# A change to a kernel

A Trainium2 kernel in Tile. Each change is traced through the code before it is run; then its result is given, and at the end why.

## The inputs

From the reference program:

~~~python
D_MODEL = 1024
BATCH = 1
SEQ = 256
DEPTH = 2
CHUNK = 64
Q_BLOCK = 128
N_MIXERS = 2
EPS = 1e-6
MLA_HEADS = 16
MLA_NOPE = 64
MLA_ROPE = 32
MLA_V = 64
MLA_Q_LORA = 384
MLA_KV_LORA = 256
MLA_IN = MLA_Q_LORA + MLA_KV_LORA + MLA_ROPE
ROPE_THETA = 10000.0
SSM_EXPAND = 2
D_INNER = SSM_EXPAND * D_MODEL
SSM_HEADDIM = 64
SSM_HEADS = D_INNER // SSM_HEADDIM
SSM_GROUPS = 4
SSM_HPG = SSM_HEADS // SSM_GROUPS
SSM_STATE = 128
SSM_CONV = 4
SSM_CHUNK = CHUNK
CONV_DIM = D_INNER + 2 * SSM_GROUPS * SSM_STATE
SSM_IN = D_INNER + CONV_DIM + SSM_HEADS
D_FF = 2816
N_EXPERTS = 8
TOP_K = 2
D_EXPERT = 2816
kernel_name = "hybrid_mla_mamba2_moe_adaln_stream"
~~~

The reference program's inputs, by name, type and shape:

~~~text
x: float32 [1, 256, 1024]
c: float32 [1, 1024]
positions: int32 [1, 256]
ada_w: float32 [2, 1024, 6144]
ada_b: float32 [2, 6144]
norm_g: float32 [2, 2, 1024]
mla_w_in: float32 [1, 1024, 672]
mla_q_norm: float32 [1, 384]
mla_kv_norm: float32 [1, 256]
mla_w_uq: float32 [1, 384, 1536]
mla_w_ukv: float32 [1, 256, 2048]
mla_w_out: float32 [1, 1024, 1024]
ssm_w_in: float32 [1, 1024, 5152]
ssm_conv_w: float32 [1, 4, 3072]
ssm_conv_b: float32 [1, 3072]
ssm_dt_bias: float32 [1, 32]
ssm_a_log: float32 [1, 32]
ssm_d: float32 [1, 32]
ssm_norm: float32 [1, 2048]
ssm_w_out: float32 [1, 2048, 1024]
ffn_w_gate: float32 [1, 1024, 2816]
ffn_w_up: float32 [1, 1024, 2816]
ffn_w_down: float32 [1, 2816, 1024]
moe_w_router: float32 [1, 1024, 8]
moe_w_gate: float32 [1, 8, 1024, 2816]
moe_w_up: float32 [1, 8, 1024, 2816]
moe_w_down: float32 [1, 8, 2816, 1024]
final_norm: float32 [1024]
~~~

## The kernel

This version passes the check below. Parts that the changes do not touch are left out, as marked.

~~~python
import math
from contextlib import ExitStack
import numpy as np
import concourse.bass as bass
import concourse.tile as tile
from concourse import mybir
from concourse.bass import ds
from concourse._compat import with_exitstack
F32 = mybir.dt.float32
F32R = mybir.dt.float32r
I32 = mybir.dt.int32
U32 = mybir.dt.uint32
AF = mybir.ActivationFunctionType
ALU = mybir.AluOpType
AX = mybir.AxisListType
PSUM = bass.MemoryType.PSUM
P = 128
S = 256
D = 1024
DC = D // P
EPS = 1e-6
NH, NOPE, ROPE, VD = 16, 64, 32, 64
QL, KVL = 384, 256
DFF = 2816
DI = 2048
SH, SHD, SG, SN = 32, 64, 4, 128
HPG = SH // SG
NE = 8
ATT_SCALE = (NOPE + ROPE) ** -0.5
NEG = -1.0e30
MAGIC = 12582912.0
C_ID, C_V, C_U, C_IOTA, C_ROT, C_FREQ = 0, 128, 256, 384, 513, 641
NCONST = 642
def const_array():
    a = np.zeros((P, NCONST), np.float32)
    k = np.arange(P)[:, None]
    j = np.arange(P)[None, :]
    a[:, C_ID:C_ID + P] = k == j
    a[:, C_V:C_V + P] = k > j
    a[:, C_U:C_U + P] = k <= j
    a[:, C_IOTA:C_IOTA + P + 1] = np.arange(P + 1)
    freq = (10000.0 ** (-np.arange(0, ROPE, 2) / ROPE)).astype(np.float32)
    a[:, C_FREQ] = freq[np.arange(P) % 16]
    rot = np.arange(P) ^ 16
    a[rot, C_ROT + np.arange(P)] = np.where(np.arange(P) % 32 < 16, -1.0, 1.0)
    return a
def rows(ap, n, off=0):
    return bass.AP(tensor=ap.tensor, offset=ap.offset + off, ap=[[P, n], [1, P]])
def bcast(ap, n, off=0, parts=P):
    return bass.AP(tensor=ap.tensor, offset=ap.offset + off, ap=[[0, parts], [1, n]])
@with_exitstack
def body(ctx: ExitStack, tc, x, c, positions, ada_w, ada_b, norm_g,
         mla_w_in, mla_q_norm, mla_kv_norm, mla_w_uq, mla_w_ukv, mla_w_out,
         ssm_w_in, ssm_conv_w, ssm_conv_b, ssm_dt_bias, ssm_a_log, ssm_d, ssm_norm, ssm_w_out,
         ffn_w_gate, ffn_w_up, ffn_w_down,
         moe_w_router, moe_w_gate, moe_w_up, moe_w_down, final_norm, consts, out,
         dbg=None, stop=None):
    nc = tc.nc
    V, A, PE, G, SP = nc.vector, nc.scalar, nc.tensor, nc.gpsimd, nc.sync
    def mark(name, ap):
        if dbg is not None and name in dbg:
            SP.dma_start(dbg[name], ap)
    per = ctx.enter_context(tc.tile_pool(name="per", bufs=1, side="left"))
    rawp = ctx.enter_context(tc.tile_pool(name="rawp", bufs=8, side="left"))
    hlp = ctx.enter_context(tc.tile_pool(name="hlp", bufs=4, side="left"))
    xctx = ctx.enter_context(ExitStack())
    px = xctx.enter_context(tc.tile_pool(name="px", bufs=1, side="right"))
    dctx = ctx.enter_context(ExitStack())
    pd = dctx.enter_context(tc.tile_pool(name="pd", bufs=1, side="right"))
    nrm = dctx.enter_context(tc.tile_pool(name="nrm", bufs=2, side="right"))
    def scoped(ectx, name, bufs=1, side="right"):
        return ectx.enter_context(tc.tile_pool(name=name, bufs=bufs, side=side, reuse_waits="tile"))
    banks = {}
    def psum(ectx, **tags):
        pool = ectx.enter_context(tc.tile_pool(name="ps" + "_".join(tags), bufs=1, space=PSUM, reuse_waits="tile"))
        banks.clear()
        banks.update({t: (pool, t, n) for t, n in tags.items()})
    def pt(tag):
        pool, tag, n = banks[tag]
        return pool.tile([P, 512], F32, tag=tag, name=tag, bufs=n)
    def raw(n):
        t = rawp.tile([P, 2048], F32, tag="raw", name="raw")
        return t[:, :n]
    def load(ap, k):
        n = ap.shape[1]
        t = raw(k * n).rearrange("p (k n) -> p k n", k=k)
        SP.dma_start(t, ap.rearrange("(k p) n -> p k n", p=P))
        return t
    def load8(ap):
        return [load(ap[h * 512:(h + 1) * 512, :], 4) for h in range(2)]
    def hilo(n):
        hi = hlp.tile([P, 1024], F32R, tag="whi", name="whi")
        lo = hlp.tile([P, 1024], F32R, tag="wlo", name="wlo")
        return hi[:, :n], lo[:, :n]
    def packed(src):
        k, h, n = src.shape[1:]
        t = hlp.tile([P, 1024], F32, tag="whi", name="wcp")[:, :k * h * n]
        A.copy(t.rearrange("p (k h n) -> p k h n", k=k, h=h), src)
        return t.rearrange("p (k m) -> p k m", k=k)
    def split(hi, lo, src):
        A.copy(hi, src)
        V.tensor_sub(lo, src, hi)
    def parts(w):
        k, n = w.shape[1], w.shape[2]
        step = min(k, 1024 // n)
        res = []
        for k0 in range(0, k, step):
            hi, lo = hilo(step * n)
            hi = hi.rearrange("p (k n) -> p k n", k=step)
            lo = lo.rearrange("p (k n) -> p k n", k=step)
            split(hi, lo, w[:, k0:k0 + step, :])
            res += [(hi[:, i, :], lo[:, i, :]) for i in range(step)]
        return res
    def unit8(w, c0, n):
        return parts(w[0][:, :, c0:c0 + n]) + parts(w[1][:, :, c0:c0 + n])
    def cols(ws, sl):
        return [(hi[:, sl], lo[:, sl]) for hi, lo in ws]
    pctx = ctx.enter_context(ExitStack())
    psum(pctx, mm=5, n=2, m=1)
    cT = pd.tile([P, DC], F32, name="cT")
    SP.dma_start(cT, c.rearrange("o (k p) -> p (o k)", p=P))
    cond = pd.tile([P, DC], F32, name="cond")
    A.activation(cond, cT, AF.Silu)
    ones = per.tile([P, P], F32, name="ones")
    g2row = per.tile([P, D], F32, name="g2row")
    V.memset(ones, 1.0)
    eps_t = per.tile([P, 1], F32, name="eps_t")
    V.memset(eps_t, EPS)
    few = per.tile([P, 2], F32, name="few")
    warm, halfpi = few[:, 0:1], few[:, 1:2]
    V.memset(halfpi, math.pi / 2)
    cst = per.tile([P, NCONST], F32, name="cst")
    ident = cst[:, C_ID:C_ID + P]
    vecs = pd.tile([P, 3, P], F32, name="vecs")
    vecT = pd.tile([P, 3, P], F32, name="vecT")
    mod = pd.tile([P, 2, 48], F32, name="mod")
    def vec_block(b, n):
        ps = pt("n")
        PE.transpose(ps[:, :n], vecs[:n, b, :], ident[:n, :n])
        V.tensor_copy(vecT[:, b, :n], ps[:, :n])
    def ada_load(i, u):
        return load8(ada_w[i, :, u * 512:(u + 1) * 512])
    def ada_sum(w, acc, soon=False):
        if soon:
            V.tensor_scalar(acc, w[0][:, 0, :], cond[:, 0:1], None, op0=ALU.mult)
        else:
            A.activation(acc, w[0][:, 0, :], AF.Copy, scale=cond[:, 0:1])
        for k in range(1, DC):
            V.scalar_tensor_tensor(acc, w[k // 4][:, k % 4, :], cond[:, k:k + 1], acc, op0=ALU.mult, op1=ALU.add)
    def ada_unit(i, u, w=None, soon=False):
        acc = nrm.tile([P, 512], F32, tag="acc", name="acc")
        ada_sum(ada_load(i, u) if w is None else w, acc, soon)
        ps = pt("m")
        for m in range(4):
            PE.transpose(ps[:, m * P:(m + 1) * P], acc[:, m * P:(m + 1) * P], ident)
        dst = mod[:, i, 4 * u:4 * u + 4]
        if soon:
            V.reduce_sum(dst, ps.rearrange("p (m k) -> p m k", m=4), axis=AX.X)
        else:
            for m in range(4):
                A.activation(acc[:, m * P:(m + 1) * P], ps[:, m * P:(m + 1) * P], AF.Copy,
                             accum_out=dst[:, m:m + 1])
        V.tensor_add(dst, dst, vecT[:, 0, 48 * i + 4 * u:48 * i + 4 * u + 4])
    gsc = pd.tile([P, 2, 2, DC], F32, name="gsc")
    def make_gsc(i, t, k0=0, k1=DC):
        sc = mod[:, i, 24 * t + 8 + k0:24 * t + 8 + k1]
        g = vecT[:, 0, 96 + 16 * i + 8 * t + k0:96 + 16 * i + 8 * t + k1]
        V.scalar_tensor_tensor(gsc[:, i, t, k0:k1], sc, 1.0, g, op0=ALU.add, op1=ALU.mult)
    hT_hi = pd.tile([P, DC, S], F32R, name="hT_hi")
    hT_lo = pd.tile([P, DC, S], F32R, name="hT_lo")
    def rstd_cols(ps, src, nch, scale, newton=False):
        acc = nrm.tile([P, S], F32, tag="ss", name="ss")
        A.activation(acc, src(0), AF.Square)
        sqs = [acc]
        for k in range(1, nch):
            sq = nrm.tile([P, S], F32, tag="sq", name="sq")
            A.activation(sq, src(k), AF.Square)
            if k == nch - 3 and not newton:
                A.activation(warm, sq[:, 0:1], AF.Sqrt)
            if k < nch - 2:
                V.tensor_add(acc, acc, sq)
            else:
                sqs.append(sq)
        for i, sq in enumerate(sqs):
            for j in range(2):
                PE.matmul(ps[:, S + j:S + j + 1], sq[:, j * P:(j + 1) * P], ones[:, 0:1],
                          start=(i == 0 and j == 0), stop=(i == len(sqs) - 1), skip_group_check=True)
        rt = nrm.tile([P, 6], F32, tag="r", name="r")
        r, ms, t = rt[:, 0:2], rt[:, 2:4], rt[:, 4:6]
        if newton:
            V.tensor_scalar(ms, ps[:, S:S + 2], scale, EPS, op0=ALU.mult, op1=ALU.add)
            V.tensor_scalar(t.bitcast(I32), ms.bitcast(I32), 1, None, op0=ALU.arith_shift_right)
            V.tensor_scalar(r.bitcast(I32), t.bitcast(I32), -1.0, float(0x5f3759df), op0=ALU.mult, op1=ALU.add)
            for _ in range(3):
                V.tensor_mul(t, r, r)
                V.scalar_tensor_tensor(t, t, -0.5, ms, op0=ALU.mult, op1=ALU.mult)
                V.scalar_tensor_tensor(r, t, 1.5, r, op0=ALU.add, op1=ALU.mult)
        else:
            A.activation(r, ps[:, S:S + 2], AF.Sqrt, bias=eps_t, scale=scale)
            V.reciprocal(r, r)
        return r
    def rstd_of(src, nch, scale, newton=False):
        ps = pt("n")
        r = rstd_cols(ps, src, nch, scale, newton)
        diag = nrm.tile([P, S], F32, tag="ss", name="diag")
        for j in range(2):
            V.tensor_scalar(diag[:, j * P:(j + 1) * P], ident, r[:, j:j + 1], None, op0=ALU.mult)
        PE.matmul(ps[:, :S], ones, diag, start=True, stop=True)
        return ps[:, :S]
    def x_rstd():
        return rstd_of(lambda k: xT[:, k, :], DC, 1.0 / D)
    def normmod(i, t, r=None, ks=range(DC), whole=None):
        r = x_rstd() if r is None else r
        for k in ks:
            g, sh = gsc[:, i, t, k:k + 1], mod[:, i, 24 * t + k:24 * t + k + 1]
            tt = nrm.tile([P, S], F32, tag="tt", name="tt")
            V.scalar_tensor_tensor(tt, xT[:, k, :], g, r, op0=ALU.mult, op1=ALU.mult)
            if whole is not None:
                A.activation(whole[:, k, :], tt, AF.Identity, bias=sh)
                continue
            a = A.activation(hT_hi[:, k, :], tt, AF.Identity, bias=sh)
            v = V.scalar_tensor_tensor(hT_lo[:, k, :], tt, sh, hT_hi[:, k, :], op0=ALU.add, op1=ALU.subtract)
        return None if whole is not None else (a, v)
    def behind(ectx, insts):
        for i in insts:
            ectx.enter_context(tc.issue_after(i.ins))
    def mm3(ps, pairs, first=True, last=True, skip=False):
        n = len(pairs)
        for i, ((whi, wlo), (ahi, alo)) in enumerate(pairs):
            PE.matmul(ps, whi, ahi, start=(first and i == 0), stop=False, skip_group_check=skip)
            PE.matmul(ps, whi, alo, start=False, stop=False, skip_group_check=skip)
            PE.matmul(ps, wlo, ahi, start=False, stop=(last and i == n - 1), skip_group_check=skip)
    def kouter(regions, act):
        n = len(act)
        for k in range(n):
            for ps, first, ws, sl in regions:
                mm3(ps, [((ws[k][0][:, sl], ws[k][1][:, sl]), act[k])], first=first and k == 0,
                    last=k == n - 1, skip=True)
    def halves(ps, ws):
        return [(ps[:, t * S:(t + 1) * S], t == 0, ws, slice(t * 128, (t + 1) * 128)) for t in range(2)]
    def resid(ps, k, i, t):
        V.scalar_tensor_tensor(xT[:, k, :], ps, mod[:, i, 24 * t + 16 + k:24 * t + 17 + k], xT[:, k, :],
                               op0=ALU.mult, op1=ALU.add)
    xT = px.tile([P, DC, S], F32, name="xT")
    act = [(hT_hi[:, k, :], hT_lo[:, k, :]) for k in range(DC)]
    with ExitStack() as lctx:
        mp = scoped(lctx, "mla")
        mctx = lctx.enter_context(ExitStack())
        mi = scoped(mctx, "mlap")
        hctx = lctx.enter_context(ExitStack())
        mh = scoped(hctx, "mlah")
        h32 = mh.tile([P, DC, S], F32, name="h32")
        def win_load(k0, n):
            return load(mla_w_in[0, k0 * P:(k0 + n) * P, :], n)
        aw = {0: ada_load(0, 0)}
        SP.dma_start(cst[:, 0:P], consts[:, 0:P])
        SP.dma_start(vecs[0:96, 0, :], rows(ada_b, 96))
        SP.dma_start(vecs[96:128, 0, :], rows(norm_g, 32))
        SP.dma_start(vecs[0:3, 2, :], rows(mla_q_norm, 3))
        SP.dma_start(vecs[3:5, 2, :], rows(mla_kv_norm, 2))
        SP.dma_start(vecs[5:21, 2, :], rows(ssm_norm, 16))
        x_in = load(x[0], 2)
        aw[2] = ada_load(0, 2)
        win = [win_load(0, 3)]
        aw[1] = ada_load(0, 1)
        aw[3] = ada_load(0, 3)
        win += [win_load(3, 3), win_load(6, 2)]
        pos_i = mi.tile([P, S], I32, tag="t2", name="pos_i", bufs=2)
        SP.dma_start(pos_i, bcast(positions, S))
        SP.dma_start(cst[:, P:], consts[:, P:])
        vec_block(0, 128)
        vec_block(2, 21)
        ada_unit(0, 0, aw[0], soon=True)
        for q in range(4):
            ps = pt("n")
            for i in range(4):
                cc, j = 2 * q + i // 2, i % 2
                PE.transpose(ps[:, i * P:(i + 1) * P], x_in[:, j, cc * P:(cc + 1) * P], ident)
            A.copy(xT[:, 2 * q:2 * q + 2, :], ps.rearrange("p (a s) -> p a s", a=2))
        r = x_rstd()
        ada_unit(0, 2, aw[2], soon=True)
        make_gsc(0, 0, 0, 4)
        normmod(0, 0, r, range(4), whole=h32)
        ps_kv, ps_rq, ps_q = pt("mm"), pt("mm"), pt("mm")
        kv = [(ps_kv[:, t * S:(t + 1) * S], t == 0, slice(QL + t * P, QL + (t + 1) * P)) for t in range(2)]
        rq = [(ps_rq[:, 0:S], True, slice(2 * P, 3 * P)),
              (ps_rq[:ROPE, S:2 * S], False, slice(QL + KVL, QL + KVL + ROPE))]
        qq = [(ps_q[:, t * S:(t + 1) * S], t == 0, slice(t * P, (t + 1) * P)) for t in range(2)]
        def win_mm(k, regions):
            for ps, first, sl in regions:
                PE.matmul(ps, win[k // 3][:, k % 3, sl], h32[:, k, :], start=first and k == 0, stop=k == DC - 1,
                          skip_group_check=True)
        for k in range(4):
            win_mm(k, kv + rq + qq)
        ada_unit(0, 1, aw[1], soon=True)
        ada_unit(0, 3, aw[3], soon=True)
        make_gsc(0, 0, 4, 8)
        normmod(0, 0, r, range(4, 8), whole=h32)
        mark("h", h32)
        qT = mp.tile([98, NH, S], F32, name="qT")
        kT = mp.tile([98, NH, S], F32, name="kT")
        G.memset(qT[96:98], 0.0)
        G.memset(qT[96:98, :, 128:192], 1.0)
        G.memset(qT[96:97, :, 128:192], 0.0)
        G.memset(qT[96:97, :, 0:64], 1.0)
# ... lines 306 to 309 left out
        pr = mh.tile([P, 5, S], F32, name="pr")
        def latent(k0, n, g0):
            r = rstd_of(lambda k: pr[:, k0 + k, :], n, 1.0 / (n * P))
            lat = mi.tile([P, n, S], F32, name=f"lat{k0}")
            for k in range(n):
                V.scalar_tensor_tensor(lat[:, k, :], pr[:, k0 + k, :], vecT[:, 2, g0 + k:g0 + k + 1], r,
                                       op0=ALU.mult, op1=ALU.mult)
            return lat
        def rope(src, n):
            tr = mi.tile([P, S], F32, tag="tr", name="tr", bufs=2)[:n]
            t1 = mi.tile([P, S], F32, tag="t1", name="t1", bufs=2)[:n]
            t2 = mi.tile([P, S], F32, tag="t2", name="t2", bufs=2)[:n]
            A.copy(tr, src)
            ps = pt("mm")
            PE.matmul(ps[:n, :S], cst[:n, C_ROT:C_ROT + n], tr, start=True, stop=True)
            V.tensor_mul(t1, tr, ct[:n, :])
            V.tensor_mul(t2, ps[:n, :S], st[:n, :])
            return t1, t2
        def mm32(ps, lhs, rhs, n):
            for k in range(n):
                PE.matmul(ps, lhs(k), rhs(k), start=(k == 0), stop=(k == n - 1))
        for k in range(4, 8):
            win_mm(k, kv)
        A.copy(pr[:, 3:5, :], ps_kv.rearrange("p (t s) -> p t s", t=2))
        ckv = latent(3, 2, 3)
        for reg in (qq, rq):
            for k in range(4, 8):
                win_mm(k, reg)
        A.copy(pr[:, 0:2, :], ps_q.rearrange("p (t s) -> p t s", t=2))
        A.copy(pr[:, 2, :], ps_rq[:, 0:S])
        cq = latent(0, 3, 0)
        ct = mp.tile([P, S], F32, name="ct")
        st = mp.tile([P, S], F32, name="st")
        ang = mi.tile([P, S], F32, tag="t1", name="ang", bufs=2)
        kk = mi.tile([P, S], F32, tag="tr", name="kk", bufs=2)
        V.tensor_copy(ang, pos_i)
        V.tensor_scalar(ang, ang, cst[:, C_FREQ:C_FREQ + 1], None, op0=ALU.mult)
        V.tensor_scalar(kk, ang, 1.0 / (2 * math.pi), None, op0=ALU.mult)
        V.tensor_scalar(kk, kk, MAGIC, None, op0=ALU.add)
        V.tensor_scalar(kk, kk, MAGIC, None, op0=ALU.subtract)
        pieces, rest = [], 2 * math.pi
        for bits in (5, 17, 26, None):
            v = rest if bits is None else math.floor(rest * 2 ** bits) / 2 ** bits
            pieces.append(v)
            rest -= v
        for v in pieces:
            V.scalar_tensor_tensor(ang, kk, -v, ang, op0=ALU.mult, op1=ALU.add)
        V.tensor_scalar(ang, ang, 3.1415925, -3.1415925, op0=ALU.min, op1=ALU.max)
        A.activation(st, ang, AF.Sin)
        V.scalar_tensor_tensor(kk, ang, -1.0, ang, op0=ALU.mult, op1=ALU.max)
        A.activation(ct, kk, AF.Sin, bias=halfpi, scale=-1.0)
        mark("ct", ct)
        mark("st", st)
        t1, t2 = rope(ps_rq[:ROPE, S:2 * S], ROPE)
        V.tensor_add(kT[64:96, 0, :], t1, t2)
        for h0, n in ((1, 1), (2, 2), (4, 4), (8, 8)):
            G.tensor_copy(kT[64:96, h0:h0 + n, :], kT[64:96, 0:n, :])
        v_sb = mp.tile([P, 2, NH * VD], F32, name="v_sb")
        wkv = [load(mla_w_ukv[0, k * P:(k + 1) * P, :], 1)[:, 0, :].rearrange("p (h n) -> p h n", h=NH)
               for k in range(2)]
        wk = [packed(wkv[k][:, :, 0:64].unsqueeze(1)) for k in range(2)]
        for t in range(8):
            ps = pt("mm")
            mm32(ps[:, :S], lambda k: wk[k][:, 0, t * P:(t + 1) * P], lambda k: ckv[:, k, :], 2)
            A.copy(kT[0:64, 2 * t, :], ps[0:64, :S])
            A.copy(kT[0:64, 2 * t + 1, :], ps[64:128, :S])
        for j in range(2):
            for nh in range(2):
                ps = pt("mm")
                mm32(ps, lambda k: ckv[:, k, j * P:(j + 1) * P], lambda k: wkv[k][:, 8 * nh:8 * nh + 8, 64:128], 2)
                V.tensor_copy(v_sb[:, j, nh * 512:(nh + 1) * 512], ps)
        hctx.close()
        pctx.close()
        psum(lctx, sc=2, tp=2, o=1, mm=2, m=1)
        mw = scoped(lctx, "mlaw", 2)
        wo = []
        def queries(b):
            w = load(mla_w_uq[0, :, b * 384:(b + 1) * 384], 3).rearrange("p k (h n) -> p k h n", h=4)
            wn, wr = packed(w[:, :, :, 0:64]), packed(w[:, :, :, 64:96])
            for t in range(2):
                ps = pt("mm")
                mm32(ps[:, :S], lambda k: wn[:, k, t * P:(t + 1) * P], lambda k: cq[:, k, :], 3)
                A.copy(qT[0:64, 4 * b + 2 * t, :], ps[0:64, :S])
                A.copy(qT[0:64, 4 * b + 2 * t + 1, :], ps[64:128, :S])
            ps = pt("mm")
            mm32(ps[:, :S], lambda k: wr[:, k, :], lambda k: cq[:, k, :], 3)
            t1, t2 = rope(ps[:, :S], P)
            V.tensor_add(t1, t1, t2)
            for q in range(4):
                A.copy(qT[64:96, 4 * b + q, :], t1[32 * q:32 * q + 32, :])
        def attend(hp):
            ops = pt("o")
            for h2 in range(2):
# ... lines 403 to 406 left out
                mx = mw.tile([P, 2], F32, tag="mx", name="mx")
                V.reduce_max(mx[:, 0:1], sc[:, 0:128], axis=AX.X)
                V.reduce_max(mx[:, 1:2], sc[:, 128:384], axis=AX.X)
                V.tensor_scalar(mx, mx, -ATT_SCALE, None, op0=ALU.mult)
                pe = mw.tile([P, 384], F32, tag="pe", name="pe", bufs=3)
                sm = mw.tile([P, 2], F32, tag="sm", name="sm")
                A.activation(pe[:, 0:128], sc[:, 0:128], AF.Exp, bias=mx[:, 0:1], scale=ATT_SCALE,
                             accum_out=sm[:, 0:1])
                A.activation(pe[:, 128:384], sc[:, 128:384], AF.Exp, bias=mx[:, 1:2], scale=ATT_SCALE,
                             accum_out=sm[:, 1:2])
                V.reciprocal(sm, sm)
                V.tensor_scalar(pe[:, 0:128], pe[:, 0:128], sm[:, 0:1], None, op0=ALU.mult)
                V.tensor_scalar(pe[:, 128:384], pe[:, 128:384], sm[:, 1:2], None, op0=ALU.mult)
                tp = pt("tp")
                for i in range(3):
                    PE.transpose(tp[:, i * P:(i + 1) * P], pe[:, i * P:(i + 1) * P], ident)
                pT = mw.tile([P, 384], F32, tag="pT", name="pT", bufs=3)
                A.copy(pT, tp[:, :384])
                r0 = h2 * 64
                vs = slice(h * 64, h * 64 + 64)
                PE.matmul(ops[r0:r0 + 64, 0:128], v_sb[:, 0, vs], pT[:, 0:128], start=True, stop=True)
                PE.matmul(ops[r0:r0 + 64, 128:256], v_sb[:, 0, vs], pT[:, 128:256], start=True, stop=False)
                PE.matmul(ops[r0:r0 + 64, 128:256], v_sb[:, 1, vs], pT[:, 256:384], start=False, stop=True)
            split(hT_hi[:, hp, :], hT_lo[:, hp, :], ops[:, :S])
        for b in range(4):
            queries(b)
            attend(2 * b)
            attend(2 * b + 1)
            ada_unit(0, 4 + b)
        mark("qT", qT)
        mark("kT", kT)
        mark("v", v_sb)
        for half in range(2):
            w = load8(mla_w_out[0, :, half * 512:(half + 1) * 512])
            for m in range(2):
                ps = pt("mm")
                ws = unit8(w, m * 256, 256)
                for t in range(2):
                    mm3(ps[:, t * S:(t + 1) * S], list(zip(cols(ws, slice(t * P, (t + 1) * P)), act)))
                for t in range(2):
                    resid(ps[:, t * S:(t + 1) * S], 4 * half + 2 * m + t, 0, 0)
            ada_unit(0, 8 + half)
        make_gsc(0, 1)
    mark("x1", xT)
    if stop == "mla":
        return
    with ExitStack() as lctx:
# ... lines 454 to 459 left out
        def ffn_gu(s):
            n = min(512, DFF - 512 * s)
            wg = load8(ffn_w_gate[0, :, s * 512:s * 512 + n])
            wu = load8(ffn_w_up[0, :, s * 512:s * 512 + n])
            ahi = fw.tile([P, 4, S], F32R, tag="ahi", name="ahi")
            alo = fw.tile([P, 4, S], F32R, tag="alo", name="alo")
            for u in range(n // 256):
                pg, pu = pt("gu"), pt("gu")
                wgs = unit8(wg, u * 256, 256)
                if s == 0 and u == 0:
                    wus = unit8(wu, u * 256, 256)
                    kouter(halves(pg, wgs) + halves(pu, wus), act)
                    behind(lctx, normed)
                else:
                    kouter(halves(pg, wgs), act)
                    wus = unit8(wu, u * 256, 256)
                    kouter(halves(pu, wus), act)
                sg = fw.tile([P, 512], F32, tag="sg", name="sg")
# ... lines 478 to 481 left out
            return ahi, alo, n // P
        def ffn_down(s, ahi, alo, nch):
            last = s == nsl - 1
            for u in range(nch // 2):
                r0 = s * 512 + u * 256
                ws = parts(load(ffn_w_down[0, r0:r0 + 256, :], 2))
                for m in range(DC):
                    sl = slice(m * 128, (m + 1) * 128)
                    for k in range(2):
                        kk = 2 * u + k
                        mm3(yps[m // 2][:, (m % 2) * S:(m % 2 + 1) * S],
                            [((ws[k][0][:, sl], ws[k][1][:, sl]), (ahi[:, kk, :], alo[:, kk, :]))],
                            first=(s == 0 and kk == 0 and m % 2 == 0),
                            last=(last and kk == nch - 1), skip=True)
        SP.dma_start(g2row, bcast(ada_b, D, off=2 * 6 * D - D))
        todo = [(0, 10), (0, 11)] + [(1, u) for u in range(8)]
        prev = None
        for s in range(nsl):
            cur = ffn_gu(s)
            if prev is not None:
                ffn_down(s - 1, *prev)
            prev = cur
            for i, u in todo[2 * s:2 * s + 2]:
                ada_unit(i, u)
        ffn_down(nsl - 1, *prev)
        make_gsc(1, 0)
        for k in range(DC):
            resid(yps[k // 2][:, (k % 2) * S:(k % 2 + 1) * S], k, 0, 1)
    mark("x2", xT)
    if stop == "ffn":
        return
    with ExitStack() as lctx:
# ... lines 514 to 518 left out
        sp2 = scoped(tctx, "ssm2")
        SP.dma_start(vecs[0:96, 1, :], rows(ssm_conv_w, 96))
        SP.dma_start(vecs[96:120, 1, :], rows(ssm_conv_b, 24))
        hrow = sp1.tile([P, 2, SH], F32, name="hrow")
        SP.dma_start(hrow[:, 0, :], bcast(ssm_dt_bias, SH))
        SP.dma_start(hrow[:, 1, :], bcast(ssm_a_log, SH))
        d_bc = sp1.tile([P, SH], F32, name="d_bc")
        SP.dma_start(d_bc, bcast(ssm_d, SH))
        vec_block(1, 120)
        dcol = sp1.tile([P, 16], F32, name="dcol")
        dv = d_bc.rearrange("p (c t) -> p c t", t=2)
        V.tensor_copy(dcol[0:64, :], dv[0:64, :, 0])
        V.tensor_copy(dcol[64:128, :], dv[64:128, :, 1])
        pick = sp1.tile([SH, SH], F32R, name="pick")
        V.tensor_copy(pick, ident[:SH, :SH])
        vmask = cst[:, C_V:C_V + P]
        umask = cst[:, C_U:C_U + P]
        normed = normmod(1, 0)
        wr = load(ssm_w_in[0, :, 5120:5152], DC)
        wb = load8(ssm_w_in[0, :, 4096:4608])
        wdt = parts(wr)
        wb0 = unit8(wb, 0, 256)
        ps, psb0 = pt("in"), pt("in")
        kouter(halves(psb0, wb0) + [(ps[:32, :S], True, wdt, slice(0, 32))], act)
        behind(lctx, normed)
        xr = sp2.tile([SH, S], F32, name="xr")
# ... lines 545 to 548 left out
        dt = sp1.tile([P, 2, SH], F32, name="dt")
        da = sp1.tile([P, 2, SH], F32, name="da")
        xb, e, z, w, q = (sp2.tile([P, 2, SH], F32, name=n) for n in ("xb", "e", "z", "w", "q"))
        V.tensor_tensor(xb, tp[:, :2 * SH].rearrange("p (j h) -> p j h", j=2),
                        hrow[:, 0, :].unsqueeze(1).to_broadcast([P, 2, SH]), ALU.add)
        V.scalar_tensor_tensor(e, xb, -1.0, xb, op0=ALU.mult, op1=ALU.max)
        A.activation(e, e, AF.Exp, scale=-1.0)
        A.activation(hrow[:, 1, :], hrow[:, 1, :], AF.Exp)
        V.tensor_scalar(z, e, 2.0, None, op0=ALU.add)
        V.reciprocal(z, z)
        V.tensor_mul(z, z, e)
        V.tensor_mul(w, z, z)
        V.tensor_scalar(q, w, 1.0 / 15.0, None, op0=ALU.mult)
        for d in (13, 11, 9, 7, 5, 3):
            V.scalar_tensor_tensor(q, q, 1.0 / d, w, op0=ALU.add, op1=ALU.mult)
        V.scalar_tensor_tensor(q, q, 1.0, z, op0=ALU.add, op1=ALU.mult)
        V.tensor_scalar(xb, xb, 0.0, None, op0=ALU.max)
        V.scalar_tensor_tensor(dt, q, 2.0, xb, op0=ALU.mult, op1=ALU.add)
        V.scalar_tensor_tensor(da, dt, -1.0, hrow[:, 1, :].unsqueeze(1).to_broadcast([P, 2, SH]),
                               op0=ALU.mult, op1=ALU.mult)
        cum_hi = sp1.tile([SH, S], F32R, name="cum_hi")
        cum_lo = sp1.tile([SH, S], F32R, name="cum_lo")
        pcum = sp1.tile([P, 2, SH], F32, name="pcum")
        cum = sp2.tile([SH, S], F32, name="cum")
# ... lines 573 to 582 left out
        def unit(w, u, evac, ps=None):
            if ps is None:
                ws = unit8(w, u * 256, 256)
                ps = pt("in")
                kouter(halves(ps, ws), act)
            for t in range(2):
                evac(2 * u + t, ps[:, t * S:(t + 1) * S])
        def conv(dst, ps, ch):
            cw = lambda j: vecT[:, 1, 24 * j + ch:24 * j + ch + 1]
            t = sc_.tile([P, S], F32, tag="cv", name="cv")
            A.activation(t, ps, AF.Identity, bias=vecT[:, 1, 96 + ch:97 + ch], scale=cw(3))
            for j in range(1, 4):
                V.scalar_tensor_tensor(t[:, j:], ps[:, :S - j], cw(3 - j), t[:, j:],
                                       op0=ALU.mult, op1=ALU.add)
            A.activation(dst, t, AF.Silu)
        bT = sp2.tile([P, SG, S], F32, name="bT")
        cmT = sp2.tile([P, SG, S], F32, name="cmT")
# ... lines 600 to 602 left out
        for u in range(2):
            unit(wc, u, lambda t, ps: conv(cmT[:, t, :], ps, 20 + t))
        mark("bT", bT)
        mark("cT", cmT)
        cb0 = sp1.tile([P, SG, S], F32, name="cb0")
        cb1 = sp1.tile([P, SG, P], F32, name="cb1")
# ... lines 609 to 619 left out
        def ssm_xdt(g, xg):
            xdt = sw.tile([P, 2, 512], F32, tag="xdt", name="xdt", bufs=1)
            for j in range(2):
                ps = pt("s")
                for t in range(4):
                    PE.transpose(ps[:, t * P:(t + 1) * P], xg[:, t, j * P:(j + 1) * P], ident)
                V.tensor_tensor(xdt[:, j, :].rearrange("p (h d) -> p h d", h=HPG),
                                ps.rearrange("p (h d) -> p h d", h=HPG),
                                dt[:, j, HPG * g:HPG * g + HPG].unsqueeze(2).to_broadcast([P, HPG, SHD]),
                                ALU.mult)
            return xdt
        def ssm_steps(g, q, m0, m1):
            ps = pt("s")
            for i in range(2):
                h = HPG * g + 2 * q + i
                one = pick[:, h:h + 1].to_broadcast([SH, P])
                PE.matmul(ps[:, i * S:(i + 1) * S], one, cum_hi, start=True, stop=False)
                PE.matmul(ps[:, i * S:(i + 1) * S], one, cum_lo, start=False, stop=True)
            for i in range(2):
                h = HPG * g + 2 * q + i
                A.activation(m0[:, 2 * q + i, :], ps[:, i * S:(i + 1) * S], AF.Relu,
                             bias=pcum[:, 0, h:h + 1], scale=-1.0)
                A.activation(m1[:, 2 * q + i, :], ps[:, i * S + P:(i + 1) * S], AF.Relu,
                             bias=pcum[:, 1, h:h + 1], scale=-1.0)
        def ssm_decay(g, m0, m1):
            A.activation(m0, m0, AF.Exp, scale=-1.0)
            A.activation(m1, m1, AF.Exp, scale=-1.0)
            V.tensor_mul(m0, m0, cb0[:, g, :].unsqueeze(1).to_broadcast([P, HPG, S]))
            V.tensor_mul(m1, m1, cb1[:, g, :].unsqueeze(1).to_broadcast([P, HPG, P]))
# ... lines 649 to 664 left out
        def ssm_norm_of(g, xg, zg):
            r = rstd_of(lambda k: xg[:, k, :], 4, 1.0 / 512, newton=True)
            yhi = sw.tile([P, 4, S], F32R, tag="zg", name="yhi", bufs=3)
            ylo = sw.tile([P, 4, S], F32R, tag="xg", name="ylo", bufs=3)
            for t in range(4):
                gn = vecT[:, 2, 5 + 4 * g + t:6 + 4 * g + t]
                V.scalar_tensor_tensor(xg[:, t, :], xg[:, t, :], gn, r, op0=ALU.mult, op1=ALU.mult)
                split(yhi[:, t, :], ylo[:, t, :], xg[:, t, :])
            return yhi, ylo
        def ssm_out(g, u, yhi, ylo):
            r0 = g * 512 + u * 256
            ws = parts(load(ssm_w_out[0, r0:r0 + 256, :], 2))
            for m in range(DC):
                sl = slice(m * 128, (m + 1) * 128)
                for k in range(2):
                    kk = 2 * u + k
                    mm3(yps[m // 2][:, (m % 2) * S:(m % 2 + 1) * S],
                        [((ws[k][0][:, sl], ws[k][1][:, sl]), (yhi[:, kk, :], ylo[:, kk, :]))],
                        first=(g == 0 and kk == 0 and m % 2 == 0),
                        last=(g == SG - 1 and kk == 3), skip=True)
        def last_gate(u):
            acc = nrm.tile([P, 512], F32, tag="acc", name="acc")
            ada_sum(ada_load(1, u), acc)
            sl = slice((u - 10) * 512, (u - 9) * 512)
            ps = pt("m")
            PE.matmul(ps, ones, acc, start=True, stop=True)
            V.tensor_add(g2row[:, sl], ps, g2row[:, sl])
        def decay_tiles():
            return (sw.tile([P, HPG, S], F32, tag="m0", name="m0"), sw.tile([P, HPG, P], F32, tag="m1", name="m1"))
# ... lines 694 to 698 left out
        for g in range(SG):
            xg = sw.tile([P, 4, S], F32, tag="xg", name="xg", bufs=3)
            zg = sw.tile([P, 4, S], F32, tag="zg", name="zg", bufs=3)
# ... lines 702 to 747 left out
    psum(rctx, tr=4, c=1, o=1, lg=1)
    x_tok = ep.tile([P, 2, D], F32, name="x_tok")
    xt_hi = ep.tile([P, 2, D], F32R, name="xt_hi")
    xt_lo = ep.tile([P, 2, D], F32R, name="xt_lo")
    wrt = er.tile([P, DC, NE], F32, name="wrt")
    wrg = er.tile([P, DC, NE], F32, name="wrg")
    SP.dma_start(wrt, moe_w_router[0].rearrange("(k p) n -> p k n", p=P))
    gain = ep.tile([P, DC], F32, name="gain")
    shift = ep.tile([P, DC], F32, name="shift")
# ... lines 757 to 763 left out
    lg0 = er.tile([P, NE], F32, name="lg0")
    V.tensor_copy(lg0, ps_lg[:, 2 * NE:3 * NE])
    ssq = er.tile([P, 2, 2], F32, name="ssq")
    r = er.tile([P, 2], F32, name="r")
    junk = er.tile([P, 512], F32, name="junk")
# ... lines 769 to 781 left out
    A.activation(r, r, AF.Sqrt, bias=eps_t, scale=1.0 / D)
    V.reciprocal(r, r)
    lg = er.tile([P, 2, NE], F32, name="lg")
# ... lines 785 to 788 left out
    top = er.tile([P, 2, 8], F32, name="top")
    tix = er.tile([P, 2, 8], U32, name="tix")
    tif = er.tile([P, 2, 2], F32, name="tif")
    wts = er.tile([P, 2, 4], F32, name="wts")
    m12 = er.tile([P, 2, 2, NE], F32, name="m12")
    sel = ep.tile([P, 2, NE], F32, name="sel")
    gates = ep.tile([P, 2, NE], F32, name="gates")
    pos = ep.tile([P, 2, NE], F32, name="pos")
# ... lines 797 to 805 left out
    ps = pt("c")
# ... lines 807 to 812 left out
    rr = ep.tile([P, 2, 2], F32R, name="rr")
    split(rr[:, 0, :], rr[:, 1, :], r)
    for (q, j), ps in pst.items():
# ... lines 816 to 828 left out
    ej = ep.tile([P, 2, S + 2 * NE], F32R, name="ej")
    zero = er.tile([P, 1], F32, name="zero")
# ... lines 831 to 835 left out
    cmx = ep.tile([P, 1], F32, name="cmx")
    cnt_i = ep.tile([P, 1], I32, name="cnt_i")
    ps = pt("o")
# ... lines 839 to 846 left out
    fn_row = ep.tile([P, D], F32, name="fn_row")
    def slots(dst, posc):
        for j in range(2):
            V.tensor_scalar(dst[:, j, :], iota, posc(j), None, op0=ALU.is_equal)
    def gather(sel2, n):
        hi = ew.tile([P, 2, DC, P], F32R, tag="xe_hi", name="xe_hi")
        lo = ew.tile([P, 2, DC, P], F32R, tag="xe_lo", name="xe_lo")
        m = n * P
        ps = pt("t")
# ... lines 856 to 859 left out
        rs = ew.tile([P, 2 * P], F32, tag="rs", name="rs", bufs=1)
        A.copy(rs[:, :m], ps[:, :m])
        for cc in range(DC):
# ... lines 863 to 866 left out
            tt = ew.tile([P, 2 * P], F32, tag="gt", name="gt")
# ... lines 868 to 873 left out
    SL = ((0, 1024), (1024, 1024), (2048, 768))
    class Expert:
        def __init__(self, wg, wu, wd, pe, gcol, xhi, xlo):
            self.wg, self.wu, self.wd, self.pe, self.gcol = wg, wu, wd, pe, gcol
            self.xhi, self.xlo = xhi, xlo
            self.acc, self.a, self.at = {}, {}, {}
        def prep(self):
            ps = pt("t")
            n = S + 2 * NE
            for j in range(2):
                PE.matmul(ps[:, :n], self.pe[:, j, :], ej[:, j, :], start=(j == 0), stop=(j == 1))
            self.pT = ew.tile([P, S], F32R, tag="peT", name="peT")
            A.copy(self.pT, ps[:, :S])
            self.gs = ew.tile([P, 1], F32, tag="gs", name="gs")
            self.gcol(self.gs, ps[:, S:S + 2 * NE].rearrange("p (z e) -> p z e", z=2))
        def stream(self, which, s):
            w = self.wg if which == "g" else self.wu
            c0, n = SL[s]
            acc = [pt("a") for _ in range(2)]
            for u in range(4):
                wr = load(w[u * 256:u * 256 + 256, c0:c0 + n], 2)
                ws = parts(wr)
                for k in range(2):
                    kk = 2 * u + k
                    self.acc3(acc, n, self.xhi[:, kk, :], self.xlo[:, kk, :], *ws[k],
                              kk == 0, kk == DC - 1)
            self.acc[which, s] = acc
        @staticmethod
        def acc3(banks, n, ahi, alo, whi, wlo, first, last):
            for a, w, f, l in ((ahi, whi, first, False), (ahi, wlo, False, False), (alo, whi, False, last)):
                for b in range((n + 511) // 512):
                    m = min(512, n - 512 * b)
                    PE.matmul(banks[b][:, :m], a, w[:, b * 512:b * 512 + m], start=f, stop=l)
        def silu(self, s):
            n = SL[s][1]
            self.sg = ew.tile([P, 1024], F32, tag="sg", name="sg")
            for b, bank in enumerate(self.acc["g", s]):
                m = min(512, n - 512 * b)
                A.activation(self.sg[:, b * 512:b * 512 + m], bank[:, :m], AF.Silu)
        def mul(self, s):
            n = SL[s][1]
            for b, bank in enumerate(self.acc["u", s]):
                m = min(512, n - 512 * b)
                sl = slice(b * 512, b * 512 + m)
                V.tensor_mul(self.sg[:, sl], self.sg[:, sl], bank[:, :m])
            self.a[s] = self.sg
        def tr(self, s):
            n = SL[s][1] // P
            self.at[s] = []
            for q in range(0, n, 4):
                m = min(4, n - q)
                hi = ew.tile([P, 4, P], F32R, tag="at_hi", name="at_hi")
                lo = ew.tile([P, 4, P], F32R, tag="at_lo", name="at_lo")
# ... lines 927 to 932 left out
        def down(self, s):
            c0, n = SL[s]
            if s == 0:
                self.y = [pt("y") for _ in range(2)]
            for q in range(0, n // P, 2):
                ws = parts(load(self.wd[c0 + q * P:c0 + (q + 2) * P, :], 2))
                for k in range(2):
                    kk = q + k
                    self.acc3(self.y, D, *self.at[s][kk], *ws[k],
                              c0 + kk == 0, c0 // P + kk == DFF // P - 1)
        def scatter(self):
            yg = ew.tile([P, D], F32, tag="sg", name="yg")
            yhi = ew.tile([P, D], F32R, tag="yhi", name="yhi", bufs=1)
            ylo = ew.tile([P, D], F32R, tag="ylo", name="ylo", bufs=1)
# ... lines 947 to 959 left out
    for e in range(NE):
        if e % 2 == 0:
            psel = ew.tile([P, 2, 2, P], F32R, tag="psel", name="psel")
# ... lines 963 to 999 left out
    with tc.If(count > P):
        pos2 = ep.tile([P, 2, NE], F32, name="pos2")
        V.tensor_scalar(pos2, pos, float(P), None, op0=ALU.subtract)
        ecur = ep.tile([P, 1], F32, name="ecur")
        V.memset(ecur, 0.0)
        with tc.For_i(0, NE, 1) as ei:
            pick = ew.tile([P, NE], F32, tag="pick", name="pick")
            pcur = ew.tile([P, 2, NE + 1], F32, tag="pcur", name="pcur")
            V.tensor_scalar(pick, iota8, ecur, None, op0=ALU.is_equal)
            psel = ew.tile([P, 2, 2, P], F32R, tag="psel", name="psel")
# ... lines 1010 to 1015 left out
            def gcol(dst, src):
                gm = ew.tile([P, 2, NE], F32, tag="gm", name="gm")
                V.tensor_mul(gm, src, pick.unsqueeze(1).to_broadcast([P, 2, NE]))
                V.reduce_sum(dst, gm, axis=AX.XY)
# ... lines 1020 to 1034 left out
    ssq = ep.tile([P, 2], F32, name="ssq")
    for j in range(2):
        ot = ew.tile([P, D], F32, tag="sg", name="ot")
# ... lines 1038 to 1043 left out
_INS = ["x", "c", "positions", "ada_w", "ada_b", "norm_g",
# ... lines 1045 to 1048 left out
def kernel(**inputs):
# ... lines 1050 to 1054 left out
    for name, a in given:
        arrays[f"in_{name}_dram"] = a
        args.append(nc.dram_tensor(f"in_{name}_dram", a.shape, mybir.dt.from_np(a.dtype),
                                   kind="ExternalInput").ap())
    args.append(nc.dram_tensor("out_0_dram", (1, S, D), F32, kind="ExternalOutput").ap())
# ... lines 1060 to 1064 left out
~~~

## The check

Each version is built for the chip and then run in the instruction-level simulator with its race detector on. The run must end, and the outputs must be finite and agree with the reference within bounds. A version can fail by a data race, a semaphore race, a deadlock, NaN or inf, wrong values, a read of memory that it has not written, or a refusal by the build. The simulator fills memory that was never written with NaN and refuses most reads of bytes that still belong to an earlier tile. Tile gives a tile its slot at its first write; tiles of one tag take their slots in the order in which the code first writes them, while other ready work may be reordered; a deadlock over slots is found when the kernel is built.

## Change 1, to the kernel above

~~~diff
--- before.py
+++ after.py
@@ -29,7 +29,7 @@
 ATT_SCALE = (NOPE + ROPE) ** -0.5
 NEG = -1.0e30
 MAGIC = 12582912.0
-C_ID, C_V, C_U, C_IOTA, C_ROT, C_FREQ = 0, 128, 256, 384, 513, 641
+C_ID, C_FREQ, C_V, C_U, C_IOTA, C_ROT = 0, 128, 129, 257, 385, 514
 NCONST = 642
 def const_array():
     a = np.zeros((P, NCONST), np.float32)
@@ -140,27 +140,40 @@
         V.tensor_copy(vecT[:, b, :n], ps[:, :n])
     def ada_load(i, u):
         return load8(ada_w[i, :, u * 512:(u + 1) * 512])
-    def ada_sum(w, acc, soon=False):
-        if soon:
-            V.tensor_scalar(acc, w[0][:, 0, :], cond[:, 0:1], None, op0=ALU.mult)
-        else:
-            A.activation(acc, w[0][:, 0, :], AF.Copy, scale=cond[:, 0:1])
+    def ada_sum(w, acc):
+        A.activation(acc, w[0][:, 0, :], AF.Copy, scale=cond[:, 0:1])
         for k in range(1, DC):
             V.scalar_tensor_tensor(acc, w[k // 4][:, k % 4, :], cond[:, k:k + 1], acc, op0=ALU.mult, op1=ALU.add)
-    def ada_unit(i, u, w=None, soon=False):
+    def ada_unit(i, u):
         acc = nrm.tile([P, 512], F32, tag="acc", name="acc")
-        ada_sum(ada_load(i, u) if w is None else w, acc, soon)
+        ada_sum(ada_load(i, u), acc)
         ps = pt("m")
         for m in range(4):
             PE.transpose(ps[:, m * P:(m + 1) * P], acc[:, m * P:(m + 1) * P], ident)
         dst = mod[:, i, 4 * u:4 * u + 4]
-        if soon:
-            V.reduce_sum(dst, ps.rearrange("p (m k) -> p m k", m=4), axis=AX.X)
-        else:
-            for m in range(4):
-                A.activation(acc[:, m * P:(m + 1) * P], ps[:, m * P:(m + 1) * P], AF.Copy,
-                             accum_out=dst[:, m:m + 1])
+        for m in range(4):
+            A.activation(acc[:, m * P:(m + 1) * P], ps[:, m * P:(m + 1) * P], AF.Copy,
+                         accum_out=dst[:, m:m + 1])
         V.tensor_add(dst, dst, vecT[:, 0, 48 * i + 4 * u:48 * i + 4 * u + 4])
+    def ada_soon(i, u, w, pe):
+        acc = nrm.tile([P, 512], F32, tag="acc", name="acc")
+        ps = pt("m")
+        first = True
+        for k in range(DC):
+            wk = w[k // 4][:, k % 4, :]
+            if k in pe:
+                for m in range(4):
+                    PE.matmul(ps[:, m:m + 1], wk[:, m * P:(m + 1) * P], cond[:, k:k + 1],
+                              start=k == pe[0] and m == 0, stop=False, skip_group_check=True)
+            elif first:
+                V.tensor_scalar(acc, wk, cond[:, k:k + 1], None, op0=ALU.mult)
+                first = False
+            else:
+                V.scalar_tensor_tensor(acc, wk, cond[:, k:k + 1], acc, op0=ALU.mult, op1=ALU.add)
+        for m in range(4):
+            PE.matmul(ps[:, m:m + 1], acc[:, m * P:(m + 1) * P], ones[:, 0:1],
+                      start=False, stop=True, skip_group_check=True)
+        V.tensor_add(mod[:, i, 4 * u:4 * u + 4], ps[:, 0:4], vecT[:, 0, 48 * i + 4 * u:48 * i + 4 * u + 4])
     gsc = pd.tile([P, 2, 2, DC], F32, name="gsc")
     def make_gsc(i, t, k0=0, k1=DC):
         sc = mod[:, i, 24 * t + 8 + k0:24 * t + 8 + k1]
@@ -201,7 +214,8 @@
         return r
     def rstd_of(src, nch, scale, newton=False):
         ps = pt("n")
-        r = rstd_cols(ps, src, nch, scale, newton)
+        return spread(ps, rstd_cols(ps, src, nch, scale, newton))
+    def spread(ps, r):
         diag = nrm.tile([P, S], F32, tag="ss", name="diag")
         for j in range(2):
             V.tensor_scalar(diag[:, j * P:(j + 1) * P], ident, r[:, j:j + 1], None, op0=ALU.mult)
@@ -252,35 +266,63 @@
         h32 = mh.tile([P, DC, S], F32, name="h32")
         def win_load(k0, n):
             return load(mla_w_in[0, k0 * P:(k0 + n) * P, :], n)
+        SP.dma_start(cst[:, 0:C_V], consts[:, 0:C_V])
+        x_in = load(x[0], 2)
+        pos_i = mi.tile([P, S], I32, tag="t2", name="pos_i", bufs=2)
+        SP.dma_start(pos_i, bcast(positions, S))
         aw = {0: ada_load(0, 0)}
-        SP.dma_start(cst[:, 0:P], consts[:, 0:P])
         SP.dma_start(vecs[0:96, 0, :], rows(ada_b, 96))
         SP.dma_start(vecs[96:128, 0, :], rows(norm_g, 32))
+        aw[2] = ada_load(0, 2)
         SP.dma_start(vecs[0:3, 2, :], rows(mla_q_norm, 3))
         SP.dma_start(vecs[3:5, 2, :], rows(mla_kv_norm, 2))
         SP.dma_start(vecs[5:21, 2, :], rows(ssm_norm, 16))
-        x_in = load(x[0], 2)
-        aw[2] = ada_load(0, 2)
         win = [win_load(0, 3)]
         aw[1] = ada_load(0, 1)
         aw[3] = ada_load(0, 3)
         win += [win_load(3, 3), win_load(6, 2)]
-        pos_i = mi.tile([P, S], I32, tag="t2", name="pos_i", bufs=2)
-        SP.dma_start(pos_i, bcast(positions, S))
-        SP.dma_start(cst[:, P:], consts[:, P:])
-        vec_block(0, 128)
-        vec_block(2, 21)
-        ada_unit(0, 0, aw[0], soon=True)
+        SP.dma_start(cst[:, C_V:], consts[:, C_V:])
+        ct = mp.tile([P, S], F32, name="ct")
+        st = mp.tile([P, S], F32, name="st")
+        ang = mi.tile([P, S], F32, tag="t1", name="ang", bufs=2)
+        kk = mi.tile([P, S], F32, tag="tr", name="kk", bufs=2)
+        V.tensor_copy(ang, pos_i)
+        V.tensor_scalar(ang, ang, cst[:, C_FREQ:C_FREQ + 1], None, op0=ALU.mult)
+        V.tensor_scalar(kk, ang, 1.0 / (2 * math.pi), None, op0=ALU.mult)
+        V.tensor_scalar(kk, kk, MAGIC, None, op0=ALU.add)
+        V.tensor_scalar(kk, kk, MAGIC, None, op0=ALU.subtract)
+        pieces, rest = [], 2 * math.pi
+        for bits in (5, 17, 26, None):
+            v = rest if bits is None else math.floor(rest * 2 ** bits) / 2 ** bits
+            pieces.append(v)
+            rest -= v
+        for v in pieces:
+            V.scalar_tensor_tensor(ang, kk, -v, ang, op0=ALU.mult, op1=ALU.add)
+        V.tensor_scalar(ang, ang, 3.1415925, -3.1415925, op0=ALU.min, op1=ALU.max)
+        A.activation(st, ang, AF.Sin)
+        V.scalar_tensor_tensor(kk, ang, -1.0, ang, op0=ALU.mult, op1=ALU.max)
+        A.activation(ct, kk, AF.Sin, bias=halfpi, scale=-1.0)
+        mark("ct", ct)
+        mark("st", st)
+        r = nrm.tile([P, 2], F32, tag="r", name="r")
+        for j in range(2):
+            A.activation(h32[:, 4 * j:4 * j + 4, :].rearrange("p k s -> p (k s)"), x_in[:, j, :], AF.Square,
+                         accum_out=r[:, j:j + 1])
+        A.activation(r, r, AF.Sqrt, bias=eps_t, scale=1.0 / D)
+        V.reciprocal(r, r)
         for q in range(4):
-            ps = pt("n")
+            ps = pt("mm")
             for i in range(4):
                 cc, j = 2 * q + i // 2, i % 2
                 PE.transpose(ps[:, i * P:(i + 1) * P], x_in[:, j, cc * P:(cc + 1) * P], ident)
             A.copy(xT[:, 2 * q:2 * q + 2, :], ps.rearrange("p (a s) -> p a s", a=2))
-        r = x_rstd()
-        ada_unit(0, 2, aw[2], soon=True)
+        r = spread(pt("n"), r)
+        vec_block(0, 128)
+        ada_soon(0, 0, aw[0], (5, 6, 7))
+        ada_soon(0, 2, aw[2], (3, 6, 7))
         make_gsc(0, 0, 0, 4)
         normmod(0, 0, r, range(4), whole=h32)
+        vec_block(2, 21)
         ps_kv, ps_rq, ps_q = pt("mm"), pt("mm"), pt("mm")
         kv = [(ps_kv[:, t * S:(t + 1) * S], t == 0, slice(QL + t * P, QL + (t + 1) * P)) for t in range(2)]
         rq = [(ps_rq[:, 0:S], True, slice(2 * P, 3 * P)),
@@ -292,8 +334,8 @@
                           skip_group_check=True)
         for k in range(4):
             win_mm(k, kv + rq + qq)
-        ada_unit(0, 1, aw[1], soon=True)
-        ada_unit(0, 3, aw[3], soon=True)
+        ada_soon(0, 1, aw[1], (3, 7))
+        ada_soon(0, 3, aw[3], (3, 6, 7))
         make_gsc(0, 0, 4, 8)
         normmod(0, 0, r, range(4, 8), whole=h32)
         mark("h", h32)
@@ -338,28 +380,6 @@
         A.copy(pr[:, 0:2, :], ps_q.rearrange("p (t s) -> p t s", t=2))
         A.copy(pr[:, 2, :], ps_rq[:, 0:S])
         cq = latent(0, 3, 0)
-        ct = mp.tile([P, S], F32, name="ct")
-        st = mp.tile([P, S], F32, name="st")
-        ang = mi.tile([P, S], F32, tag="t1", name="ang", bufs=2)
-        kk = mi.tile([P, S], F32, tag="tr", name="kk", bufs=2)
-        V.tensor_copy(ang, pos_i)
-        V.tensor_scalar(ang, ang, cst[:, C_FREQ:C_FREQ + 1], None, op0=ALU.mult)
-        V.tensor_scalar(kk, ang, 1.0 / (2 * math.pi), None, op0=ALU.mult)
-        V.tensor_scalar(kk, kk, MAGIC, None, op0=ALU.add)
-        V.tensor_scalar(kk, kk, MAGIC, None, op0=ALU.subtract)
-        pieces, rest = [], 2 * math.pi
-        for bits in (5, 17, 26, None):
-            v = rest if bits is None else math.floor(rest * 2 ** bits) / 2 ** bits
-            pieces.append(v)
-            rest -= v
-        for v in pieces:
-            V.scalar_tensor_tensor(ang, kk, -v, ang, op0=ALU.mult, op1=ALU.add)
-        V.tensor_scalar(ang, ang, 3.1415925, -3.1415925, op0=ALU.min, op1=ALU.max)
-        A.activation(st, ang, AF.Sin)
-        V.scalar_tensor_tensor(kk, ang, -1.0, ang, op0=ALU.mult, op1=ALU.max)
-        A.activation(ct, kk, AF.Sin, bias=halfpi, scale=-1.0)
-        mark("ct", ct)
-        mark("st", st)
         t1, t2 = rope(ps_rq[:ROPE, S:2 * S], ROPE)
         V.tensor_add(kT[64:96, 0, :], t1, t2)
         for h0, n in ((1, 1), (2, 2), (4, 4), (8, 8)):
~~~

### Trace

**Step 1. The diff, in order.**
- Constants: `C_FREQ` moves to 128, `C_V` to 129, `C_U` to 257, `C_IOTA` to 385 and `C_ROT` to 514.
- `ada_sum` loses `soon`, and `ada_unit` loses `soon` and `w`. A new `ada_soon` uses tag `acc` (nrm), bank `m` and columns 0..3.
- `rstd_of` is divided, and `spread(ps, r)` becomes its second half (tag `ss`, a bank from `n`).
- Load order: `cst[:, 0:C_V]`, `x_in` and `pos_i` come first. `aw[2]` precedes the `vecs` block 2 loads, and `cst[:, C_V:]` stays last.
- The angle chain (`ct`, `st`, `ang`, `kk`) moves ahead of the transposes.
- The norm of x comes from Square with `accum_out` over `x_in`, with `h32` as scratch and `r` as a [P,2] tile of tag `r`.
- The x transposes move from tag `n` to tag `mm`; the `vec_block` calls move.
- Four `ada_unit(..., soon=True)` calls become `ada_soon`. The old angle block is removed.

**Step 2. Constant columns.** The ranges are id 0..127, freq 128, V 129..256, U 257..384, iota 385..513 (129 columns) and rot 514..641. The end is 642 = `NCONST`, with no overlap. The two DMAs cover 0..128 and 129..641, so every column is written once. Odd starts are legal, because an fp32 operand needs only 4-byte alignment. Printed readers use the names. Readers of iota in lines left out cannot be checked.

**Step 3. Does the frequency column arrive before the early angle chain?** `cst[:, C_FREQ:C_FREQ + 1]` is column 128, inside `cst[:, 0:C_V]`, the first of the new DMAs. `pos_i` is loaded before `ang` reads it. `halfpi` has its memset near the top. `ang`, `kk`, `ct` and `st` are each written whole before being read. The later rope reads `ct[:n, :]` and `st[:n, :]` under the same names, still in `mp`. `C_ROT` lies in the last load, and Tile's dependency holds rope's matmul for it.

**Step 4. Tags t1, tr, t2 (bufs=2).** The first writes run `pos_i` (t2), `ang` (t1), `kk` (tr), then rope's `tr`, `t1`, `t2`. The second of each takes the other slot. The third, in `queries`, needs the first released, and the last uses of `ang`, `kk` and `pos_i` wait on nothing from rope. No cycle.

**Step 5. Raw slots: can the SP loads wait for ever?** There are eight slots: `x_in` 1, `aw[0]` 2 (3 in all), `aw[2]` 2 (5), `win[0]` 1 (6), `aw[1]` 2 (8). `aw[3]` needs two more, and `win[1]`, `win[2]` one each: four releases.
- `x_in` is freed by the two Squares and the 16 transposes. These need ident (first load) and mm banks. Earlier on ACT stand the Sins, whose inputs are loaded already.
- `aw[0]` is freed by `ada_soon(0, 0, ...)`, which needs `cond`, `acc` and bank `m`. That gives three slots.
- The fourth comes from `aw[2]`. Bank `m` must first be freed by the `tensor_add` that reads `vecT[:, 0]`, made by `vec_block(0, 128)` from `vecs` rows loaded before `aw[2]`.

None of these needs `aw[3]`, the later `win` tiles or `cst[:, C_V:]`. `vec_block(2, 21)` reads rows loaded before `win[0]`. `win_mm` for k=0..3 uses `win[0]` and, at k=3, `win[1]`. That tile is third in line for the four releases, all fed by work ahead of it. The wait graph has no cycle.

**Step 6. The x norm.** `x_in` is [P,2,1024], partition p of index j holding token 128j+p. `h32[:, 4 * j:4 * j + 4, :]` flattens to 4·256 = 1024 contiguous elements, equal to `x_in[:, j, :]`. So `r[:, j]` is the sum of squares of token 128j+p, the same value the former column S+j carried. Both columns are written before Sqrt. `accum_out` needs no clearing: `sm` in `attend` is used so and then divides. Sqrt with `scale=1.0 / D` and `bias=eps_t`, then reciprocal, matches the former path. The scratch in `h32` is overwritten whole by `normmod(..., whole=h32)` over k 0..3 and 4..7, before `win_mm` reads each chunk.

**Step 7. spread.** Diag column j*128+t holds `r[t, j]` on row t; `ones` as stationary sums the rows and broadcasts. `start=True` over 256 columns defines all of them. In `rstd_of` the argument `rstd_cols(...)` is evaluated before `spread` runs, so the order is kept. The tile lives in bank `n` until the last `normmod`. `vec_block` 0 and 2 use the other slot in turn, and `latent` comes after that `normmod`. The [P,2] tile shares tag `r` with [P,6] tiles, and the slot takes the maximum.

**Step 8. mm banks.** There are five. Transposes take four and `ps_kv` the fifth; `ps_rq` and `ps_q` wait for copies into `xT` that depend only on transposes. Later `rope` and the k tiles find the earlier slots freed.

**Step 9. ada_soon arithmetic.** The matmul of `wk[:, m * P:(m + 1) * P]` with `cond[:, k:k + 1]` gives at row n the sum over p of w[p, 128m+n]·cond[p, k]. Chunks outside `pe` go into `acc`, then `ones[:, 0:1]` sums over p. For pe=(5,6,7), DVE takes 0..4 and PE 5..7. For (3,6,7), DVE takes 0,1,2,4,5. For (3,7), DVE takes 0,1,2,4,5,6. Chunk 0 is never in `pe`, so `tensor_scalar` initialises `acc`. Each chunk is counted once. The output is [128,1], the shape `rstd_cols` already writes.

**Step 10. Do the start flags damage partial sums?** Only k=`pe[0]`, m=0 has `start=True`. By the Trainium skill's PSUM page, it clears the bits of the whole 2 KiB bank in the quadrants written, here all four as M=128. Then m=1..3 without start find clear bits and overwrite; k=6, 7 and the `acc` matmuls find set bits and add. A reorder of m=1 ahead of m=0 would break column 1. Both write one bank of one tile, and there Tile keeps two TensorE instructions in queue order, so m=1 stays behind m=0. Later k write the same columns and are ordered by that. The TensorE page states that matmuls start and complete in program order. No other group is open in the bank, since `m` has one slot, released by the `tensor_add`.

**Step 11. DVE operands.** `V.tensor_add(mod..., ps[:, 0:4], vecT...)` has one PSUM input, and columns 0..3 are all written. `vecT[:, 0]` exists by then. `make_gsc(0, 0, 0, 4)` reads mod 8..11 (unit 2), and shift 0..3 comes from unit 0. The second half uses units 3 and 1. All are written beforehand.

**Step 12. Remaining callers.** `ada_unit(0, 4 + b)`, `ada_unit(0, 8 + half)`, `ada_unit(i, u)` and `ada_sum(ada_load(1, u), acc)` match the new signatures. SBUF growth is nil. The rounding changes are of fp32 order. Lines 306 to 309 are left out and not judged.

**Step 13. Weighing.** No fault was found. The riskiest new access is the shared-bank accumulation in `ada_soon`; `start=k == pe[0] and m == 0` with clear bits for columns 1..3 closes it. Next is the raw slot chain, closed by the early `cst[:, 0:C_V]` and `vecs` loads. The forecast is a pass.

Verdict before the run: it passes the check (chance of passing: 87 in 100).

### Result

The version passed the check.

## Why change 1 passed

A near version deadlocked:

~~~text
DeadlockException: Deadlock detected!
Tile m_219 (needed by I-223, InstMatmult from kernel.py::166) is waiting for a slot of tag 'm' (without tag= or offset=, a tile's tag is its name) of pool 'psmm_n_m' (bufs=1); all of that tag's slots are held by m_195.
Tile acc_306 (needed by I-308, InstTensorScalarPtr from kernel.py::169) is waiting for a slot of tag 'acc' (without tag= or offset=, a tile's tag is its name) of pool 'nrm' (bufs=2); all of that tag's slots are held by acc_218, acc_285.
[cut]
~~~

From that version to this one:

~~~diff
--- before.py
+++ after.py
@@ -307,6 +307,6 @@
         r = nrm.tile([P, 2], F32, tag="r", name="r")
         for j in range(2):
-            sq = rawp.tile([P, D], F32, tag="raw", name="sq")
-            A.activation(sq, x_in[:, j, :], AF.Square, accum_out=r[:, j:j + 1])
+            A.activation(h32[:, 4 * j:4 * j + 4, :].rearrange("p k s -> p (k s)"), x_in[:, j, :], AF.Square,
+                         accum_out=r[:, j:j + 1])
         A.activation(r, r, AF.Sqrt, bias=eps_t, scale=1.0 / D)
         V.reciprocal(r, r)
~~~

The fragile place is the chain of `raw` slots (eight) through the x norm. In the passing version the Squares write into `h32`, so `r` needs only `x_in` and no further slot. Then `spread(pt("n"), r)` can write its `n` tile, `vec_block(0, 128)` follows, and the `tensor_add` in `ada_soon(0, 0, ...)` gets `vecT` and frees bank `m`.

The near version took each Square's output from `rawp`, tag `raw`. By code order those tiles come after `x_in`, `aw[0]`, `aw[2]`, `win[0]`, `aw[1]` (8 slots) and `aw[3]`, `win[1]`, `win[2]` (4 more), so the first needs a fifth release. Only the two of `aw[0]` could come. `x_in` is held by the Square itself, and `win[0]` waits for `h32`, hence for `r`. `aw[2]` and `aw[1]` wait for bank `m`. That bank waits for `vecT`, whose `n` tile is first written after that of `spread`, which waits for `r`.

The message fits: `m_219` waits while `m_195` holds tag `m`, and `acc_306` waits behind `acc_218` and `acc_285`. Likely `m_195` is the bank of the first `ada_soon`; the printed part is cut before any `raw` line. The deciding rule, that tiles of one tag are first written in code order, is stated with the check. The slot shortage for `m` and `acc` is the message's.

On a chip. No chip run of this version is shown, and a pass in the simulator leaves that open.

The trace in hindsight. The forecast was right. Step 5 decided it: it counts eight slots taken and four releases needed, and finds them without a cycle. It leaves out one link, that the `n` tile of `vec_block(0, 128)` comes after that of `spread`, so bank `m` also depends on `r` and the Squares. Step 6 sees that the Square scratch lies in `h32` but does not tie this to the slot count. The run settles that the slot order builds, and that the start flags in `ada_soon` give right values in the simulator. The iota readers of step 2 and lines 306 to 309 of step 12 were left out of the print; the pass covers them only in the simulator.

To carry over. When a moved computation needs scratch, check whether its tile comes from a tag that later loads have already queued for. Follow every tag whose first writes come in code order, PSUM tags included, from that computation back to the releases it waits for.
